# A change to a kernel

A Trainium2 kernel in Tile for eight cores. Each change is traced through the code before it is run; then its result is given, and at the end why.

## The inputs

From the reference program:

~~~python
D_MODEL = 1024
BATCH = 1
SEQ = 1024
DEPTH = 1
GRID_W = 64
CTX_LEN = 256
RET_HEADS = 4
RET_DV = D_MODEL // (2 * RET_HEADS)
RET_DK = RET_DV // 2
HG_HEADS = 4
HG_DV = D_MODEL // (2 * HG_HEADS)
HG_DK = HG_DV
RET_QK_W = RET_HEADS * RET_DK
RET_V_W = RET_HEADS * RET_DV
HG_K_W = HG_HEADS * HG_DK
HG_V_W = HG_HEADS * HG_DV
PROJ_WIDTHS = (RET_QK_W, RET_QK_W, RET_V_W, RET_V_W, HG_K_W, HG_K_W, HG_K_W, HG_V_W, HG_V_W)
PROJ_W = sum(PROJ_WIDTHS)
CHUNK = 64
ROPE_BASE = 10000.0
EPS = 1e-6
N_EXPERTS = 32
TOP_K = 4
D_FF = D_MODEL
SWIGLU_LIMIT = 7.0
SWIGLU_ALPHA = 1.702
MOE_BLOCK = 128
kernel_name = "hybrid_retention_hgrn2_moe_dit"
_drawn_inputs = setup_float32
def setup_float32(seed: int = 0) -> dict:
    key = jax.random.key(0)
    ks = jax.random.split(key, 20)
    f32 = jnp.float32
    sd = D_MODEL ** -0.5
    nrm = lambda k, s: jax.random.normal(k, s, f32)
    return {
        "x": nrm(ks[0], (BATCH, SEQ, D_MODEL)),
        "c": nrm(ks[1], (BATCH, D_MODEL)),
        "ctx": nrm(ks[2], (BATCH, CTX_LEN, D_MODEL)),
        "c_ctx": nrm(ks[3], (D_MODEL,)),
        "w_ada": nrm(ks[4], (DEPTH, D_MODEL, 6 * D_MODEL)) * sd,
        "b_ada": nrm(ks[5], (DEPTH, 6 * D_MODEL)) * 0.02,
        "norm_mix_w": 1.0 + 0.02 * nrm(ks[6], (DEPTH, D_MODEL)),
        "norm_ffn_w": 1.0 + 0.02 * nrm(ks[7], (DEPTH, D_MODEL)),
        "w_in": nrm(ks[8], (DEPTH, D_MODEL, PROJ_W)) * sd,
        "w_out": nrm(ks[9], (DEPTH, D_MODEL, D_MODEL)) * sd,
        "hg_lb": nrm(ks[10], (DEPTH + 1, 2, HG_K_W)) * 0.5,
        "hg_norm_w": 1.0 + 0.02 * nrm(ks[11], (DEPTH, HG_DV)),
        "router_w": nrm(ks[12], (DEPTH, D_MODEL, N_EXPERTS)) * sd,
        "router_b": nrm(ks[13], (DEPTH, N_EXPERTS)) * 0.01,
        "w1": nrm(ks[14], (DEPTH, N_EXPERTS, D_MODEL, 2 * D_FF)) * sd,
        "b1": nrm(ks[15], (DEPTH, N_EXPERTS, 2 * D_FF)) * 0.02,
        "w2": nrm(ks[16], (DEPTH, N_EXPERTS, D_FF, D_MODEL)) * (D_FF ** -0.5),
        "b2": nrm(ks[17], (DEPTH, N_EXPERTS, D_MODEL)) * 0.02,
        "norm_final_w": 1.0 + 0.02 * nrm(ks[18], (D_MODEL,)),
    }
def setup_float32(seed=0):
    import zlib
    import numpy as np
    out = dict(_drawn_inputs(seed))
    spreads = {}
    factors = {'hg_lb': 2.714,
     'hg_norm_w': 2.982,
     'router_b': 2.855,
     'b1': 6.587,
     'b2': 8.0,
     'norm_final_w': 2.874}
    for name, (base, spread) in spreads.items():
        noise = np.random.default_rng([zlib.crc32(name.encode()), seed]).standard_normal(out[name].shape)
        drawn = base * np.exp(spread * noise) if base else spread * noise
        out[name] = jnp.asarray(drawn.astype(out[name].dtype))
    for name, factor in factors.items():
        out[name] = (out[name] * factor).astype(out[name].dtype)
    return out
def setup_inputs():
    return {k: jnp.asarray(v).astype(jnp.bfloat16) for k, v in setup_float32(0).items()}
~~~

## The kernel

This version passes the check below. Parts that the changes do not touch are left out, as marked.

~~~python
import contextlib
import numpy as np
import ml_dtypes
import concourse.bass as bass
import concourse.tile as tile
from concourse import mybir
from concourse.kernels.custom_comms.mesh import (
    tile_mesh_allgather_device,
    tile_mesh_alltoall_device,
    tile_mesh_reducescatter_device,
)
BF = mybir.dt.bfloat16
F32 = mybir.dt.float32
I32 = mybir.dt.int32
U16 = mybir.dt.uint16
U32 = mybir.dt.uint32
ACT = mybir.ActivationFunctionType
OP = mybir.AluOpType
AX = mybir.AxisListType
GROUPS = [list(range(8))]
DEBUG = False
P = 128
D = 1024
CAP = 256
BIG = 8192.0
# ... lines 26 to 33 left out
def _tables():
    bf = ml_dtypes.bfloat16
    ident = np.eye(P, dtype=np.float32)
# ... lines 37 to 39 left out
    inv = 10000.0 ** (-np.arange(n_freq, dtype=np.float64) / n_freq)
    t = np.arange(1024)
    row, col = t // 64, t % 64
# ... lines 43 to 57 left out
    cols = np.zeros((8, P, 8), np.float32)
    for pid in range(8):
# ... lines 60 to 64 left out
        dec[pid, :, P:] = np.exp(lg * (np.arange(P) + 1))[None, :]
        cols[pid, :, 0] = np.exp(lg * (127 - np.arange(P))) * 64 ** -0.5
        cols[pid, :, 1] = np.exp(lg * (255 - np.arange(P))) * 64 ** -0.5
        cols[pid, :, 2] = np.exp(lg * 128)
        for j in range(4):
            cols[pid, :, 3 + j] = 4 * pid + j
        cols[pid, :, 7] = pid
    lt = np.triu(np.ones((P, P), np.float32), 1)
    consts = np.concatenate(
        [ident, anti, perm, ksel, lt, np.ones((P, P), np.float32),
         np.tile(np.arange(CAP, dtype=np.float32), (P, 1))], axis=1).astype(bf)
    causal = np.tile(np.triu(np.ones((P, P), np.uint16))[:, None, :], (1, 4, 1))
    meta = np.zeros((P, 64), np.float32)
# ... lines 78 to 83 stand in the diff
    trow = np.zeros((P, 8, 2), np.float32)
    trow[:, :, 0] = np.arange(P)[:, None]
    trow[:, :, 1] = 128 * np.arange(8)[None, :]
    return dict(ia=ia, rope=rope.astype(bf), dec=dec.astype(bf), cols=cols, consts=consts,
                causal=causal, meta=meta, sel2=sel2, trow=trow.astype(bf))
def kernel(tc, ins, outs):
    nc = tc.nc
    pid = nc.partition_id()
    dr = pid % 2
    hd = pid // 2
# ... lines 94 to 100 stand in the diff
        if DEBUG:
            shp = list(ap.shape)
            t = nc.dram_tensor("dbg_" + name, shp, dt)
            nc.sync.dma_start(out=t[tuple(slice(None) for _ in shp)], in_=ap)
    with (
# ... lines 106 to 111 stand in the diff
        def ps16():
            return psum.tile([P, 1024], BF, tag="ps", name="psb")
        cst = keep.tile([P, 6 * P + CAP], BF, name="cst")
        nc.sync.dma_start(out=cst[:], in_=T["consts"][:, :])
        ident, anti, perm, ksel, ltri, ones = (cst[:, i * P:(i + 1) * P] for i in range(6))
        iota = cst[:, 6 * P:6 * P + CAP]
        cols = keep.tile([P, 8], F32, name="cols")
        nc.sync.dma_start(out=cols[:], in_=T["cols"][bass.ds(pid, 1)].rearrange("o p c -> (o p) c"))
        meta = keep.tile([P, 64], F32, name="meta")
# ... lines 121 to 127 stand in the diff
            ee = bass.ds(e, 1)
# ... lines 129 to 134 stand in the diff
            with tc.sbuf_pool(name="p1", bufs=1) as pa:
# ... lines 136 to 143 stand in the diff
                ia = pa.tile([P, P], BF, name="ia")
# ... lines 145 to 151 stand in the diff
                        j = i - 2
                        src = ins["x"][0, bass.ds(j * P + dr * ((7 - 2 * j) * P), P), :]
                    nc.sync.dma_start(out=xt[:], in_=src)
                    xs.append(xt)
# ... lines 156 to 159 left out
                for o, n, off in wcols:
                    nc.sync.dma_start(
                        out=wt[:, :, o:o + n],
                        in_=ins["w_in"][0, :, bass.ds(off, n)].rearrange("(k p) n -> p k n", p=P))
                nw = pa.tile([P, 8], BF, name="nw")
                with nc.allow_non_contiguous_dma(reason="column layout of a vector"):
                    nc.sync.dma_start(out=nw[:], in_=ins["norm_mix_w"][0, :].rearrange("(k p) -> p k", p=P))
                    hlb = pa.tile([P, 2], BF, name="hlb")
                    for i in range(2):
                        nc.sync.dma_start(
                            out=hlb[:, i:i + 1],
                            in_=ins["hg_lb"][i, bass.ds(dr, 1), bass.ds(hd * 128, 128)].rearrange("o p -> p o"))
                    hgn = mix.tile([P, 1], BF, name="hgn")
                    nc.sync.dma_start(out=hgn[:], in_=ins["hg_norm_w"][:, :].rearrange("o p -> p o"))
                rope = base.tile([P, 2, 1024], BF, name="rope")
                nc.sync.dma_start(out=rope[:], in_=T["rope"][bass.ds(dr, 1)].rearrange("o p a t -> (o p) a t"))
                dec = base.tile([P, 256], BF, name="dec")
                nc.sync.dma_start(out=dec[:], in_=T["dec"][bass.ds(pid, 1)].rearrange("o p c -> (o p) c"))
                causal = base.tile([P, 4, P], U16, name="causal")
                nc.sync.dma_start(out=causal[:], in_=T["causal"][:, :, :])
                zero = pa.tile([P, D], BF, name="zero")
# ... lines 181 to 186 stand in the diff
                nc.scalar.activation(out=ce[:], in_=ctf, func=ACT.Exp, scale=-1.0)
                nc.vector.tensor_scalar(ce[:], ce[:], 1.0, None, OP.add)
                nc.vector.reciprocal(ce[:], ce[:])
                cs = pa.tile([P, 2, 8], BF, name="cs")
                nc.vector.tensor_tensor(cs[:].rearrange("p a k -> p (a k)"), ce[:], ctf, OP.mult)
                mine = pa.tile([2, 768], F32, name="mine")
                for j in range(2):
                    pt = ps32()
                    for k in range(8):
                        nc.tensor.matmul(pt[:2, :384], cs[:, :, k], wada[:, k, j * 384:(j + 1) * 384],
                                         start=k == 0, stop=k == 7)
                    nc.vector.tensor_tensor(mine[:, j * 384:(j + 1) * 384], pt[:2, :384],
                                            bada[:, j * 384:(j + 1) * 384], OP.add)
# ... lines 200 to 203 left out
                idf = pa.tile([16, 16], F32, name="idf")
# ... lines 205 to 208 left out
                pv = pt[:, 0:32].rearrange("p (w a) -> p a w", w=2)
                sh1 = pa.tile([P, 8, 2], F32, name="sh1")
                a1 = pa.tile([P, 8, 2], F32, name="a1")
                nc.vector.tensor_copy(sh1[:], pv[:, 0:8, :])
                nc.vector.tensor_scalar(a1[:], pv[:, 8:16, :], 1.0, None, OP.add)
                nc.vector.tensor_tensor(a1[:], a1[:], nw[:].unsqueeze(2).to_broadcast([P, 8, 2]), OP.mult)
                lbc = base.tile([P, 4], F32, name="lbc")
                nc.vector.tensor_tensor(lbc[:, 0:1], hlb[:, 1:2], hlb[:, 0:1], OP.subtract)
                nc.scalar.activation(out=lbc[:, 0:1], in_=lbc[:, 0:1], func=ACT.Exp)
                nc.vector.tensor_scalar(lbc[:, 0:1], lbc[:, 0:1], 1.0, None, OP.add)
                nc.vector.reciprocal(lbc[:, 0:1], lbc[:, 0:1])
                nc.vector.tensor_scalar(lbc[:, 0:1], lbc[:, 0:1], LB_FLOOR, None, OP.max)
                nc.vector.tensor_scalar(lbc[:, 1:2], lbc[:, 0:1], -1.0, 1.0, OP.mult, OP.add)
                nc.vector.tensor_scalar(lbc[:, 2:3], lbc[:, 1:2], -1.0, None, OP.mult)
                ss = pa.tile([P, 10], F32, name="ss")
# ... lines 224 to 235 stand in the diff
                    jrs = []
                    for c in range(c0, c0 + nch):
                        jr = pa.tile([P, P], BF, name="jr", tag="jr", bufs=4)
                        nc.vector.tensor_scalar(jr[:], ia[:], rs[:, c:c + 1], None, OP.mult)
                        jrs.append(jr)
                    w = 1 if gi == 0 else 0
                    n = nch * P
                    for k in range(8):
                        pt = ps32()
                        for q, c in enumerate(range(c0, c0 + nch)):
# ... lines 246 to 248 left out
                        if k % 2:
                            nc.scalar.activation(out=dst, in_=pt[:, :n], func=ACT.Identity,
                                                 scale=a1[:, k, w:w + 1], bias=sh1[:, k, w:w + 1])
# ... lines 252 to 289 left out
            mix2 = ctx.enter_context(tc.sbuf_pool(name="mix2", bufs=1, reuse_waits="tile"))
            wout = mix2.tile([P, 8, D], BF, name="wout")
            nc.sync.dma_start(out=wout[:], in_=ins["w_out"][0].rearrange("(k p) n -> p k n", p=P))
            with tc.sbuf_pool(name="p2", bufs=1, reuse_waits="tile") as pa:
                qkr = pa.tile([P, 1280], BF, name="qkr")
                for i in range(2):
                    pt = ps32()
                    nc.tensor.matmul(pt[:], perm, qk[:, 256 + i * 512:768 + i * 512], start=True, stop=True)
                    rt = pa.tile([P, 512], BF, name="rt", tag="rt", bufs=2)
# ... lines 299 to 421 left out
                for c in range(8):
# ... lines 423 to 427 left out
                    po = ps32()
# ... lines 429 to 432 left out
                    nc.vector.tensor_copy(send[:, bass.ds(slot[c], 1), 0:256].rearrange("p o f -> p (o f)"), po[:, 0:256])
                    if c < 7:
                        pk = ps32()
                        nc.tensor.matmul(pk[:64, 0:P], ktok[:, 2 + c, :], vt[:, 2 + c, 0:P], start=True, stop=True)
                        pk2 = ps32()
                        nc.tensor.matmul(pk2[:, 0:P], khT[:, 2 + c, :], vt[:, 2 + c, P:2 * P], start=True, stop=True)
                        nc.vector.scalar_tensor_tensor(sr[:], sr[:], cols[:64, 2:3], pk[:64, 0:P], OP.mult, OP.add)
# ... lines 440 to 445 stand in the diff
                nff = pb.tile([P, D], BF, name="nff")
                nc.sync.dma_start(out=nff[:], in_=ins["norm_ffn_w"][0:1, :].partition_broadcast(P))
                rw = pb.tile([P, 8, 32], BF, name="rw")
                nc.sync.dma_start(out=rw[:], in_=ins["router_w"][0].rearrange("(k p) e -> p k e", p=P))
                rb = pb.tile([P, 32], BF, name="rb")
                nc.sync.dma_start(out=rb[:], in_=ins["router_b"][0:1, :].partition_broadcast(P))
                def row(t, v):
                    nc.sync.dma_start(out=t[:], in_=ada_rows[0:1, v * D:(v + 1) * D].partition_broadcast(P))
                g1r = pb.tile([P, D], F32, name="g1r")
                sh2r = pb.tile([P, D], F32, name="sh2r")
                a2r = pb.tile([P, D], F32, name="a2r")
                row(g1r, 2)
# ... lines 458 to 470 left out
                pg = ps32()
# ... lines 472 to 491 left out
                for j in range(2):
                    js = slice(j * 512, (j + 1) * 512)
                    py = ps32()
                    for k in range(8):
                        nc.tensor.matmul(py[:], mT[:, k, :], wout[:, k, js], start=k == 0, stop=k == 7)
                    nc.vector.tensor_tensor(hlat[:, js], py[:], g1r[:, js], OP.mult)
                    nc.vector.tensor_tensor(hlat[:, js], hlat[:, js], xo[:, js], OP.add)
                    jk = pb.tile([P, 512], BF, name="jk", tag="jk", bufs=2)
                    nc.scalar.activation(out=jk[:], in_=hlat[:, js], func=ACT.Square, accum_out=hs2[:, j:j + 1])
                rs2 = pb.tile([P, 1], F32, name="rs2")
                nc.vector.tensor_tensor(rs2[:], hs2[:, 0:1], hs2[:, 1:2], OP.add)
                nc.scalar.activation(out=rs2[:], in_=rs2[:], func=ACT.Ln, scale=1.0 / D, bias=epsc[:])
                nc.scalar.activation(out=rs2[:], in_=rs2[:], func=ACT.Exp, scale=-0.5)
                vf = pb.tile([P, D], F32, name="vf")
                v = pb.tile([P, D], BF, name="v")
# ... lines 507 to 512 stand in the diff
                vT = pb.tile([P, 8, P], BF, name="vT")
                nc.scalar.copy(vT[:].rearrange("p k t -> p (k t)"), pt[:])
                pl = ps32()
                for k in range(8):
                    nc.tensor.matmul(pl[:, 0:32], vT[:, k, :], rw[:, k, :], start=k == 0, stop=k == 7)
                lg = pb.tile([P, 32], F32, name="lg")
                nc.vector.tensor_tensor(lg[:], pl[:, 0:32], rb[:], OP.add)
                dbg("lg", lg[:])
                m8 = pb.tile([P, 8], F32, name="m8")
                nc.vector.max(m8[:], lg[:])
                lm = pb.tile([P, 32], F32, name="lm")
                nm = pb.tile([P, 1], F32, name="nm")
                nc.vector.tensor_scalar(nm[:], m8[:, 0:1], -1.0, None, OP.mult)
                nc.scalar.activation(out=lm[:], in_=lg[:], func=ACT.Exp, bias=nm[:])
                gs = pb.tile([P, 1], F32, name="gs")
                ge = pb.tile([P, 32], F32, name="ge")
                nc.vector.scalar_tensor_tensor(ge[:], lg[:], m8[:, 3:4], lm[:], OP.is_ge, OP.mult, accum_out=gs[:])
# ... lines 530 to 708 stand in the diff
                js = slice(j * 512, (j + 1) * 512)
                t4 = pe.tile([P, 512], F32, name="t4", tag="t4", bufs=2)
                nc.vector.tensor_tensor(t4[:], g2r[:, js], yown[:, js], OP.mult)
                nc.vector.tensor_tensor(hlat[:, js], hlat[:, js], t4[:], OP.add)
                jk = pe.tile([P, 512], BF, name="jk", tag="jkc", bufs=2)
                nc.scalar.activation(out=jk[:], in_=hlat[:, js], func=ACT.Square, accum_out=fs[:, j:j + 1])
            fr = pe.tile([P, 1], F32, name="fr")
            nc.vector.tensor_tensor(fr[:], fs[:, 0:1], fs[:, 1:2], OP.add)
            nc.scalar.activation(out=fr[:], in_=fr[:], func=ACT.Ln, scale=1.0 / D, bias=epsc[:])
            nc.scalar.activation(out=fr[:], in_=fr[:], func=ACT.Exp, scale=-0.5)
            nc.vector.scalar_tensor_tensor(fo[:], hlat[:], fr[:], nfw[:], OP.mult, OP.mult)
            fall = pe.tile([P, 8, D], BF, name="fall")
            tile_mesh_allgather_device(tc, fall[:], fo[:], "R p f -> S p R f", replica_groups=GROUPS)
            nc.sync.dma_start(out=outs[0][0].rearrange("(r p) f -> p r f", r=8), in_=fall[:])
~~~

## The check

Each version is built for the chip and then run in the instruction-level simulator with its race detector on. The run must end, and the outputs must be finite and agree with the reference within bounds. A version can fail by a data race, a semaphore race, a deadlock, NaN or inf, wrong values, a read of memory that it has not written, or a refusal by the build. The simulator fills memory that was never written with NaN and refuses most reads of bytes that still belong to an earlier tile. Tile gives a tile its slot at its first write; tiles of one tag take their slots in the order in which the code first writes them, while other ready work may be reordered; a deadlock over slots is found when the kernel is built.

## Change 1, to the kernel above

~~~diff
--- before.py
+++ after.py
@@ -78,6 +78,7 @@
     meta[:, 0:32] = np.arange(32)[None, :]
     meta[:, 32] = np.arange(P)
     meta[:, 33] = 1024 + np.arange(P)
+    meta[:, 34] = -(1024 + np.arange(P))
     sel2 = np.zeros((2, P + 2), np.float32)
     sel2[0, :P] = 1.0
     sel2[:, P:] = np.eye(2)
@@ -94,7 +95,7 @@
     T = {k: nc.inline_tensor(v, name="tab_" + k) for k, v in _tables().items()}
     w1, w2 = ins["w1"], ins["w2"]
     part = nc.dram_tensor("moe_part", [1024 + P, D], BF)
-    vall_d = nc.dram_tensor("v_all", [1024, D], BF)
+    vall_d = nc.dram_tensor("v_all", [1024 + P, D], BF)
     ada_d = nc.dram_tensor("ada_all", [2, 8, 768], F32)
     ada_rows = ada_d[:, :, :].rearrange("w r f -> w (r f)")
     def dbg(name, ap, dt=F32):
@@ -106,6 +107,7 @@
         tc.sbuf_pool(name="keep", bufs=1) as keep,
         tc.sbuf_pool(name="wring", bufs=2) as wring,
         tc.psum_pool(name="psum", bufs=8) as psum,
+        contextlib.ExitStack() as stack,
     ):
         def ps32(shape=None):
             return psum.tile([P, 512], F32, tag="ps", name="ps")
@@ -121,7 +123,6 @@
         nc.sync.dma_start(out=meta[:], in_=T["meta"][:, :])
         trow = keep.tile([P, 8, 2], BF, name="trow")
         nc.sync.dma_start(out=trow[:], in_=T["trow"][:, :, :])
-        hlat = keep.tile([P, D], F32, name="hlat")
         def load_w(e, pool):
             a = pool.tile([P, 8, 2048], BF, tag="w1", name="w1t")
             b = pool.tile([P, 8, 1024], BF, tag="w2", name="w2t")
@@ -129,6 +130,8 @@
             nc.sync.dma_start(out=a[:], in_=w1[0, ee].rearrange("o (k p) f -> p (o k) f", p=P))
             nc.sync.dma_start(out=b[:], in_=w2[0, ee].rearrange("o (k p) f -> p (o k) f", p=P))
             return a, b
+        late_ctx = contextlib.ExitStack()
+        stack.enter_context(late_ctx)
         with tc.sbuf_pool(name="mix", bufs=1) as mix, contextlib.ExitStack() as ctx:
             recv = mix.tile([P, 8, 384], BF, name="recv")
             base = ctx.enter_context(tc.sbuf_pool(name="base", bufs=1))
@@ -136,8 +139,8 @@
                 ct = pa.tile([P, 2, 8], BF, name="ct")
                 nc.sync.dma_start(out=ct[:, 0, :], in_=ins["c"][0, :].rearrange("(p k) -> p k", p=P))
                 nc.sync.dma_start(out=ct[:, 1, :], in_=ins["c_ctx"][:].rearrange("(p k) -> p k", p=P))
-                wada = pa.tile([P, 8, 768], BF, name="wada")
-                nc.sync.dma_start(out=wada[:], in_=ins["w_ada"][0].rearrange("(p k) n -> p k n", p=P))
+                wada = pa.tile([P, 8, 1280], BF, name="wada", tag="wu")[:, :, 0:768]
+                nc.sync.dma_start(out=wada, in_=ins["w_ada"][0].rearrange("(p k) n -> p k n", p=P))
                 bada = pa.tile([2, 768], BF, name="bada")
                 for i in range(2):
                     nc.sync.dma_start(out=bada[i:i + 1, :], in_=ins["b_ada"][:, :])
@@ -145,7 +148,7 @@
                 nc.sync.dma_start(out=ia[:], in_=T["ia"][bass.ds(dr, 1)].rearrange("o p c -> (o p) c"))
                 xs = []
                 for i in range(10):
-                    xt = pa.tile([P, D], BF, name="xt", tag="xt", bufs=6)
+                    xt = pa.tile([P, D], BF, name="xt", tag="xt", bufs=8)
                     if i < 2:
                         src = ins["ctx"][0, bass.ds(i * P + dr * ((1 - 2 * i) * P), P), :]
                     else:
@@ -181,6 +184,7 @@
                 nc.vector.memset(zero[:], 0.0)
                 for i in range(9):
                     nc.sync.dma_start(out=part[i * P:(i + 1) * P, :], in_=zero[:])
+                nc.sync.dma_start(out=vall_d[1024:1024 + P, :], in_=zero[:])
                 wts = [load_w(4 * pid + i, wring) for i in range(2)]
                 ce = pa.tile([P, 16], F32, name="ce")
                 ctf = ct[:].rearrange("p a k -> p (a k)")
@@ -224,12 +228,12 @@
                 rs = pa.tile([P, 10], F32, name="rs")
                 epsc = keep.tile([P, 1], F32, name="epsc")
                 nc.vector.memset(epsc[:], EPS)
-                uT = pa.tile([P, 8, 1280], BF, name="uT")
+                uT = pa.tile([P, 8, 1280], BF, name="uT", tag="wu")
                 groups = [(0, 2), (2, 4), (6, 4)]
                 for gi, (c0, nch) in enumerate(groups):
                     sl = slice(c0, c0 + nch)
                     for c in range(c0, c0 + nch):
-                        junk = pa.tile([P, D], BF, name="junk", tag="junk", bufs=2)
+                        junk = pa.tile([P, D], BF, name="junk", tag="junk", bufs=1)
                         nc.scalar.activation(out=junk[:], in_=xs[c][:], func=ACT.Square, accum_out=ss[:, c:c + 1])
                     nc.scalar.activation(out=rs[:, sl], in_=ss[:, sl], func=ACT.Ln, scale=1.0 / D, bias=epsc[:])
                     nc.scalar.activation(out=rs[:, sl], in_=rs[:, sl], func=ACT.Exp, scale=-0.5)
@@ -440,6 +444,8 @@
                         nc.vector.scalar_tensor_tensor(sh[:], sh[:], dcy[:, c:c + 1], pk2[:, 0:P], OP.mult, OP.add)
                 dbg("send", send[:], BF)
                 tile_mesh_alltoall_device(tc, recv[:], send[:], "R p S f -> S p R f", replica_groups=GROUPS)
+            late = late_ctx.enter_context(tc.sbuf_pool(name="late", bufs=1, side="right", reuse_waits="tile"))
+            hlat = late.tile([P, D], F32, name="hlat")
             with tc.sbuf_pool(name="pb", bufs=1) as pb:
                 xo = pb.tile([P, D], BF, name="xo")
                 nc.sync.dma_start(out=xo[:], in_=ins["x"][0, bass.ds(pid * P, P), :])
@@ -507,6 +513,7 @@
                 nc.vector.scalar_tensor_tensor(vf[:], hlat[:], rs2[:], a2r[:], OP.mult, OP.mult)
                 nc.vector.tensor_tensor(v[:], vf[:], sh2r[:], OP.add)
                 dbg("v", v[:], BF)
+                tile_mesh_allgather_device(tc, vall_d[0:1024, :], v[:], "R p f -> S (R p) f", replica_groups=GROUPS)
                 pt = ps16()
                 for k in range(8):
                     nc.tensor.transpose(pt[:, k * P:(k + 1) * P], v[:, k * P:(k + 1) * P], ident)
@@ -530,179 +537,279 @@
                 nc.vector.reciprocal(gs[:], gs[:])
                 gmine = pb.tile([P, 32], F32, name="gmine")
                 nc.vector.tensor_scalar(gmine[:], ge[:], gs[:], None, OP.mult)
-                gall = keep.tile([P, 8, 32], F32, name="gall")
-                tile_mesh_allgather_device(tc, gall[:], gmine[:], "R p f -> S p R f", replica_groups=GROUPS)
-                tile_mesh_allgather_device(tc, vall_d[:, :], v[:], "R p f -> S (R p) f", replica_groups=GROUPS)
-                dbg("gall", gall[:])
+                idf32 = pb.tile([P, P], F32, name="idf32")
+                nc.vector.tensor_copy(idf32[:], ident)
+                ptg = ps32()
+                nc.tensor.transpose(ptg[:32, 0:P], gmine[:], idf32[:])
+                gmT = pb.tile([32, P], F32, name="gmT")
+                nc.vector.tensor_copy(gmT[:], ptg[:32, 0:P])
+                gT = late.tile([32, 8, P], F32, name="gT")
+                tile_mesh_allgather_device(tc, gT[:], gmT[:], "R p f -> S p R f", replica_groups=GROUPS, stream="gate")
+                gh = pb.tile([32, 2, P], BF, name="gh")
+                nc.vector.tensor_copy(gh[:, 0, :], gmT[:])
+                nc.vector.tensor_tensor(gh[:, 1, :], gmT[:], gh[:, 0, :], OP.subtract)
+                b2t = pb.tile([32, D], BF, name="b2t")
+                nc.sync.dma_start(out=b2t[:], in_=ins["b2"][0])
+                g2r = late.tile([P, D], F32, name="g2r")
+                row(g2r, 5)
+                for j in range(2):
+                    js = slice(j * 512, (j + 1) * 512)
+                    pq = ps32()
+                    for z in range(2):
+                        nc.tensor.matmul(pq[:], gh[:, z, :], b2t[:, js], start=z == 0, stop=z == 1)
+                    t5 = pb.tile([P, 512], F32, name="t5", tag="t5", bufs=2)
+                    nc.vector.tensor_tensor(t5[:], pq[:], g2r[:, js], OP.mult)
+                    nc.vector.tensor_tensor(hlat[:, js], hlat[:, js], t5[:], OP.add)
         with (
             tc.sbuf_pool(name="wring2", bufs=1) as wring2,
             tc.sbuf_pool(name="pc", bufs=1) as pc,
         ):
             wts.append(load_w(4 * pid + 2, wring2))
             wts.append(load_w(4 * pid + 3, wring))
-            gflat = gall[:].rearrange("p b e -> p (b e)")
-            mk = pc.tile([P, 8, 32], F32, name="mk")
-            mkf = mk[:].rearrange("p b e -> p (b e)")
-            nc.vector.tensor_scalar(mkf, gflat, 0.0, None, OP.is_gt)
+            NL = CAP // P
+            br = pc.tile([64, P], BF, name="br")
+            nc.sync.dma_start(out=br[:], in_=ins["b1"][0, bass.ds(4 * pid, 4), :].rearrange("o (a p) -> (o a) p", p=P))
+            bc4 = pc.tile([P, 4, 16], F32, name="bc4")
+            pt = ps16()
+            nc.tensor.transpose(pt[:, 0:64], br[:], ident[:64, :64])
+            nc.vector.tensor_copy(bc4[:].rearrange("p e a -> p (e a)"), pt[:, 0:64])
+            nc.vector.tensor_scalar(bc4[:, :, 8:16], bc4[:, :, 8:16], 1.0, None, OP.add)
+            gbuf, lbuf, sbuf_, acts = [], [], [], []
+            for i in range(2):
+                for lst, nm in ((gbuf, "g"), (lbuf, "l"), (sbuf_, "s")):
+                    t = pc.tile([P, 2, CAP], BF, name=f"{nm}{i}")
+                    nc.gpsimd.memset(t[:], 0.0)
+                    lst.append(t)
+            rhs = pc.tile([P, 5, 8, 6], BF, name="rhs")
+            nc.gpsimd.memset(rhs[:], 0.0)
+            for i in range(5):
+                nc.gpsimd.tensor_copy(rhs[:, i, :, 0:2], trow[:])
+                nc.gpsimd.memset(rhs[:, i, :, 4:5], 1.0)
+            idf = pc.tile([32, 32], F32, name="idf2")
+            nc.gpsimd.tensor_copy(idf[:], ident[:32, :32])
+            oho = pc.tile([P, 32], F32, name="oho")
+            pg = ps32()
+            for i in range(8):
+                nc.tensor.transpose(pg[:, i * 32:(i + 1) * 32], gT[:, i, :], idf[:])
             mkb = pc.tile([P, 8, 32], BF, name="mkb")
-            nc.vector.tensor_copy(mkb[:].rearrange("p b e -> p (b e)"), mkf)
-            mc = pc.tile([P, 9, 32], BF, name="mc")
-            nc.vector.memset(mc[:, 0, :], 0.0)
-            for i in range(8):
-                nc.vector.tensor_tensor(mc[:, i + 1, :], mc[:, i, :], mkb[:, i, :], OP.add)
+            nc.vector.tensor_scalar(mkb[:].rearrange("p b e -> p (b e)"), pg[:, 0:256], 0.0, None, OP.is_gt)
+            gall = pc.tile([P, 8, 32], F32, name="gall")
+            nc.scalar.copy(gall[:].rearrange("p b e -> p (b e)"), pg[:, 0:256])
+            inv = pc.tile([P, 8, 32], F32, name="inv")
+            nc.vector.tensor_scalar(inv[:].rearrange("p b e -> p (b e)"), pg[:, 0:256], 0.0, BIG, OP.is_le, OP.mult)
             pp = ps32()
-            nc.tensor.matmul(pp[:, 0:256], ltri, mkb[:].rearrange("p b e -> p (b e)"), start=True, stop=False)
-            nc.tensor.matmul(pp[:, 0:256], ones, mc[:, 0:8, :].rearrange("p b e -> p (b e)"), start=False, stop=True)
-            pcn = ps32()
-            nc.tensor.matmul(pcn[:, 0:32], ones, mc[:, 8, :], start=True, stop=True)
-            posm = pc.tile([P, 8, 32], F32, name="posm")
-            nc.vector.scalar_tensor_tensor(posm[:].rearrange("p b e -> p (b e)"), mkf, -BIG, pp[:, 0:256], OP.mult, OP.add)
+            nc.tensor.matmul(pp[:, 0:256], ltri, mkb[:].rearrange("p b e -> p (b e)"), start=True, stop=False,
+                             skip_group_check=True)
+            nc.tensor.matmul(pp[:, 256:288], ones, mkb[:, 0, :], start=True, stop=False, skip_group_check=True)
+            nc.tensor.matmul(pp[:, 32:256], ones, mkb[:, 0:1, :].to_broadcast([P, 7, 32]), start=False, stop=False,
+                             skip_group_check=True)
+            for i in range(1, 8):
+                nc.tensor.matmul(pp[:, 32 * i + 32:288], ones, mkb[:, i:i + 1, :].to_broadcast([P, 8 - i, 32]),
+                                 start=False, stop=i == 7, skip_group_check=True)
+            posb = pc.tile([P, 8, 32], F32, name="posb")
+            nc.vector.tensor_tensor(posb[:].rearrange("p b e -> p (b e)"), inv[:].rearrange("p b e -> p (b e)"),
+                                    pp[:, 0:256], OP.add)
             cnt = pc.tile([P, 32], F32, name="cnt")
-            nc.vector.tensor_copy(cnt[:], pcn[:, 0:32])
-            nov = pc.tile([P, 32], F32, name="nov")
-            tmp = pc.tile([P, 32], F32, name="tmp")
-            nc.vector.tensor_scalar(nov[:], cnt[:], float(CAP), None, OP.is_gt)
-            for q in range(2, 1024 // CAP):
-                nc.vector.tensor_scalar(tmp[:], cnt[:], float(CAP * q), None, OP.is_gt)
-                nc.vector.tensor_tensor(nov[:], nov[:], tmp[:], OP.add)
-            on32 = pc.tile([P, 32], F32, name="on32")
-            nc.vector.memset(on32[:], 1.0)
-            oend = pc.tile([P, 32], F32, name="oend")
-            nc.vector.tensor_tensor_scan(oend[:], on32[:], nov[:], 0.0, OP.mult, OP.add)
-            obase = pc.tile([P, 32], F32, name="obase")
-            nc.vector.tensor_tensor(obase[:], oend[:], nov[:], OP.subtract)
-            totov = pc.tile([P, 1], I32, name="totov")
-            nc.vector.tensor_copy(totov[:], oend[:, 31:32])
-            def onehot_own(i):
-                oh = pc.tile([P, 32], F32, name="oh", tag="oh", bufs=2)
-                nc.vector.tensor_scalar(oh[:], meta[:, 0:32], cols[:, 3 + i:4 + i], None, OP.is_equal)
-                off = pc.tile([P, 1], F32, name="off", tag="off", bufs=2)
-                nc.vector.memset(off[:], BIG)
-                return oh, off
-            def onehot_ov(base):
-                o = pc.tile([P, 1], F32, name="oid", tag="oid", bufs=2)
-                nc.vector.tensor_scalar(o[:], cols[:, 7:8], float(base), None, OP.add)
-                oh = pc.tile([P, 32], F32, name="oh", tag="oh", bufs=2)
-                nc.vector.tensor_scalar(tmp[:], obase[:], o[:], None, OP.is_le)
-                nc.vector.scalar_tensor_tensor(oh[:], oend[:], o[:], tmp[:], OP.is_gt, OP.mult)
-                st = pc.tile([P, 2], F32, name="st", tag="st", bufs=2)
-                t2 = pc.tile([P, 32], F32, name="t2", tag="t2", bufs=2)
-                nc.vector.tensor_scalar(t2[:], obase[:], -1.0, o[:], OP.mult, OP.add)
-                nc.vector.tensor_scalar(t2[:], t2[:], 1.0, None, OP.add)
-                nc.vector.tensor_tensor(t2[:], t2[:], oh[:], OP.mult)
-                nc.vector.tensor_reduce(st[:, 0:1], t2[:], AX.X, OP.add)
-                off = pc.tile([P, 1], F32, name="off", tag="off", bufs=2)
-                nc.vector.tensor_scalar(off[:], st[:, 0:1], -float(CAP), BIG, OP.mult, OP.add)
-                nc.vector.tensor_tensor(t2[:], oh[:], meta[:, 0:32], OP.mult)
-                nc.vector.tensor_reduce(st[:, 1:2], t2[:], AX.X, OP.add)
-                ei = pc.tile([P, 1], I32, name="ei", tag="ei", bufs=2)
-                nc.vector.tensor_copy(ei[:], st[:, 1:2])
-                return oh, off, ei
-            def lists(oh, off):
-                t3 = pc.tile([P, 8, 32], F32, name="t3", tag="t3", bufs=1)
-                ohb = oh[:].unsqueeze(1).to_broadcast([P, 8, 32])
-                rp = pc.tile([P, 8], F32, name="rp", tag="rp", bufs=2)
-                gc = pc.tile([P, 8], F32, name="gc", tag="gc", bufs=2)
-                nc.vector.tensor_tensor(t3[:], posm[:], ohb, OP.mult)
-                nc.vector.tensor_reduce(rp[:], t3[:], AX.X, OP.add)
-                nc.vector.tensor_scalar(rp[:], rp[:], off[:], None, OP.add)
-                nc.vector.tensor_tensor(t3[:], gall[:], ohb, OP.mult)
-                nc.vector.tensor_reduce(gc[:], t3[:], AX.X, OP.add)
-                rhs = pc.tile([P, 8, 5], BF, name="rhs", tag="rhs", bufs=2)
-                nc.vector.tensor_copy(rhs[:, :, 0:2], trow[:])
-                nc.vector.tensor_copy(rhs[:, :, 2], gc[:])
-                nc.vector.tensor_tensor(rhs[:, :, 3], gc[:], rhs[:, :, 2], OP.subtract)
-                nc.vector.memset(rhs[:, :, 4], 1.0)
+            nc.scalar.copy(cnt[:], pp[:, 256:288])
+            rp4 = pc.tile([P, 8, 4], F32, name="rp4")
+            nc.vector.tensor_copy(rp4[:], posb[:, :, bass.ds(4 * pid, 4)])
+            gc4 = pc.tile([P, 4, 8], F32, name="gc4")
+            nc.vector.tensor_copy(gc4[:].rearrange("p e b -> p b e"), gall[:, :, bass.ds(4 * pid, 4)])
+            nc.vector.tensor_copy(rhs[:, 0:4, :, 2], gc4[:])
+            nc.vector.tensor_tensor(rhs[:, 0:4, :, 3], gc4[:], rhs[:, 0:4, :, 2], OP.subtract)
+            nf = pc.tile([P, 16], F32, name="nf")
+            ni = pc.tile([P, 16], I32, name="ni")
+            nc.vector.tensor_scalar(nf[:, 0:4], cnt[:, bass.ds(4 * pid, 4)], 1.0, float(CAP), OP.max, OP.min)
+            nc.vector.tensor_scalar(nf[:, 4:8], nf[:, 0:4], float(P), 511.0, OP.is_gt, OP.mult)
+            nc.vector.tensor_scalar(nf[:, 4:8], nf[:, 4:8], 1.0, None, OP.add)
+            nc.vector.tensor_copy(ni[:, 0:8], nf[:, 0:8])
+            CE = [mybir.EngineType.PE, mybir.EngineType.DVE, mybir.EngineType.Activation]
+            def lists(i, cols_):
                 sel = pc.tile([P, 8, CAP], BF, name="sel", tag="sel", bufs=2)
                 for bl in range(8):
-                    nc.vector.tensor_scalar(sel[:, bl, :], iota, rp[:, bl:bl + 1], None, OP.is_equal)
-                out = []
-                for hf in range(CAP // P):
-                    pi = ps32()
+                    nc.vector.tensor_scalar(sel[:, bl, :], iota, cols_[bl], None, OP.is_equal)
+                pi = ps32()
+                for hf in range(NL):
                     for bl in range(8):
-                        nc.tensor.matmul(pi[:, 0:5], sel[:, bl, hf * P:(hf + 1) * P], rhs[:, bl, :],
+                        nc.tensor.matmul(pi[:, hf * 6:hf * 6 + 6], sel[:, bl, hf * P:(hf + 1) * P], rhs[:, i, bl, :],
                                          start=bl == 0, stop=bl == 7)
-                    li = pc.tile([P, 8], F32, name="li", tag="li", bufs=4)
-                    nc.vector.tensor_copy(li[:, 0:5], pi[:, 0:5])
-                    nc.vector.tensor_tensor(li[:, 5:6], li[:, 0:1], li[:, 1:2], OP.add)
-                    nc.vector.tensor_tensor(li[:, 2:3], li[:, 2:3], li[:, 3:4], OP.add)
-                    nc.vector.tensor_scalar(li[:, 6:7], li[:, 4:5], -1.0, 1.0, OP.mult, OP.add)
-                    nc.vector.scalar_tensor_tensor(li[:, 6:7], li[:, 6:7], meta[:, 33:34], li[:, 5:6], OP.mult, OP.add)
-                    ix = pc.tile([P, 2], I32, name="ix", tag="ix", bufs=4)
-                    nc.vector.tensor_copy(ix[:], li[:, 5:7])
-                    out.append((li, ix))
-                return out
-            def bias_cols(e):
-                br = pc.tile([16, P], BF, name="br", tag="br", bufs=2)
-                nc.gpsimd.dma_start(out=br[:], in_=ins["b1"][0, bass.ds(e, 1), :].rearrange("o (a p) -> (o a) p", p=P))
-                b2r = pc.tile([1, D], BF, name="b2r", tag="b2r", bufs=2)
-                nc.gpsimd.dma_start(out=b2r[:], in_=ins["b2"][0, bass.ds(e, 1), :])
-                pt = ps16()
-                nc.tensor.transpose(pt[:, 0:16], br[:], ident[:16, :16])
-                bc = pc.tile([P, 16], F32, name="bc", tag="bc", bufs=2)
-                nc.vector.tensor_copy(bc[:], pt[:, 0:16])
-                return bc, b2r
-            def chunk(e, oh, off, wt_):
-                w1t, w2t = wt_
-                bc, b2r = bias_cols(e)
-                ls = lists(oh, off)
+                li = pc.tile([P, NL, 3], F32, name="li", tag="li", bufs=3)
+                nc.vector.tensor_reduce(li[:].rearrange("p h a -> p (h a)"),
+                                        pi[:, 0:6 * NL].rearrange("p (h two) -> p h two", two=2), AX.X, OP.add)
+                tr = pc.tile([P, NL], F32, name="tr", tag="tr", bufs=2)
+                nc.vector.tensor_scalar(tr[:], li[:, :, 2], meta[:, 34:35], meta[:, 33:34], OP.mult, OP.add)
+                ix = pc.tile([P, NL], I32, name="ix", tag="ix", bufs=5)
+                nc.vector.tensor_tensor(ix[:], li[:, :, 0], tr[:], OP.add)
+                xgs = []
+                for hf in range(NL):
+                    xg = pc.tile([P, D], BF, name="xg", tag="xg", bufs=4)
+                    nc.gpsimd.indirect_dma_start(out=xg[:], out_offset=None, in_=vall_d[:, :],
+                                                 in_offset=bass.IndirectOffsetOnAxis(ap=ix[:, hf:hf + 1].bitcast(U32), axis=0))
+                    xgs.append(xg)
+                gcol = pc.tile([P, NL], F32, name="gcol", tag="gcol", bufs=5)
+                nc.scalar.copy(gcol[:], li[:, :, 1])
+                return gcol, ix, xgs
+            def shapes(i, n, n2):
+                regs = {}
+                for eng, kinds in ((nc.tensor, (0, 1)), (nc.vector, (0,)), (nc.scalar, (0, 1))):
+                    for kd in kinds:
+                        r = eng.shape_register(2 * i + kd)
+                        eng.move_shape([r], [((1, n if kd == 0 else n2),)])
+                        regs[(eng, kd)] = r
+                return regs
+            def transposed(xgs):
                 xT = pc.tile([P, 8, CAP], BF, name="xT", tag="xT", bufs=2)
-                for hf, (li, ix) in enumerate(ls):
-                    xg = pc.tile([P, D], BF, name="xg", tag="xg", bufs=2)
-                    nc.gpsimd.indirect_dma_start(out=xg[:], out_offset=None, in_=vall_d[:, :],
-                                                 in_offset=bass.IndirectOffsetOnAxis(ap=ix[:, 0:1].bitcast(U32), axis=0))
+                for hf, xg in enumerate(xgs):
                     pt = ps16()
                     for k in range(8):
                         nc.tensor.transpose(pt[:, k * P:(k + 1) * P], xg[:, k * P:(k + 1) * P], ident)
-                    nc.scalar.copy(xT[:, :, hf * P:(hf + 1) * P], pt[:].rearrange("p (k t) -> p k t", k=8))
+                    pv = pt[:].rearrange("p (k t) -> p k t", k=8)
+                    nc.scalar.copy(xT[:, 0:4, hf * P:(hf + 1) * P], pv[:, 0:4])
+                    nc.vector.tensor_copy(xT[:, 4:8, hf * P:(hf + 1) * P], pv[:, 4:8])
+                return xT
+            def ffn(bc, gcol, ix, xT, wt_, regs):
+                w1t, w2t = wt_
+                rt, rv, ra = regs[(nc.tensor, 0)], regs[(nc.vector, 0)], regs[(nc.scalar, 0)]
                 act = pc.tile([P, 8, CAP], BF, name="act", tag="act", bufs=2)
                 for f in range(8):
+                    h, b = f % 2, (f // 2) % 2
                     pgl = ps32()
                     for z in range(2):
+                        o = pgl[:, z * CAP:(z + 1) * CAP].shape_from_register(rt)
                         for k in range(8):
-                            nc.tensor.matmul(pgl[:, z * CAP:(z + 1) * CAP],
-                                             w1t[:, k, z * D + f * P:z * D + (f + 1) * P], xT[:, k, :],
-                                             start=k == 0, stop=k == 7)
-                    g = pc.tile([P, CAP], F32, name="g", tag="g", bufs=2)
-                    l = pc.tile([P, CAP], F32, name="l", tag="l", bufs=2)
-                    s = pc.tile([P, CAP], F32, name="s", tag="s", bufs=2)
-                    nc.vector.tensor_scalar(g[:], pgl[:, 0:CAP], bc[:, f:f + 1], 7.0, OP.add, OP.min)
-                    nc.scalar.activation(out=s[:], in_=g[:], func=ACT.Sigmoid, scale=1.702)
-                    nc.vector.tensor_scalar(l[:], pgl[:, CAP:2 * CAP], bc[:, 8 + f:9 + f], 7.0, OP.add, OP.min)
-                    nc.vector.tensor_scalar(l[:], l[:], -7.0, 1.0, OP.max, OP.add)
-                    nc.vector.tensor_tensor(g[:], g[:], s[:], OP.mult)
-                    nc.vector.tensor_tensor(act[:, f, :], g[:], l[:], OP.mult)
-                for hf, (li, ix) in enumerate(ls):
-                    ys = pc.tile([P, D], BF, name="ys", tag="ys", bufs=2)
+                            nc.tensor.matmul(o, w1t[:, k, z * D + f * P:z * D + (f + 1) * P],
+                                             xT[:, k, :].shape_from_register(rt), start=k == 0, stop=k == 7)
+                    g, l, s = gbuf[b], lbuf[b], sbuf_[b]
+                    nc.vector.tensor_scalar(g[:, h, :].shape_from_register(rv), pgl[:, 0:CAP].shape_from_register(rv),
+                                            bc[:, f:f + 1], 7.0, OP.add, OP.min)
+                    nc.scalar.activation(out=s[:, h, :].shape_from_register(ra), in_=g[:, h, :].shape_from_register(ra),
+                                         func=ACT.Sigmoid, scale=1.702)
+                    nc.vector.tensor_scalar(l[:, h, :].shape_from_register(rv), pgl[:, CAP:2 * CAP].shape_from_register(rv),
+                                            bc[:, 8 + f:9 + f], 8.0, OP.add, OP.min)
+                    if h == 1:
+                        fl = lambda t: t[:].rearrange("p h n -> p (h n)")
+                        a2 = act[:, f - 1:f + 1, :].rearrange("p h n -> p (h n)")
+                        nc.vector.scalar_tensor_tensor(a2, fl(l), -6.0, fl(g), OP.max, OP.mult)
+                        nc.vector.tensor_tensor(a2, a2, fl(s), OP.mult)
+                for hf in range(NL):
+                    ys = pc.tile([P, D], BF, name="ys", tag="ys", bufs=3)
                     for j in range(2):
                         js = slice(j * 512, (j + 1) * 512)
                         py = ps32()
-                        nc.tensor.matmul(py[:], ones[0:1, :], b2r[:, js], start=True, stop=False)
+                        dyn = (lambda ap, eng: ap.shape_from_register(regs[(eng, 1)])) if hf else (lambda ap, eng: ap)
                         for f in range(8):
-                            nc.tensor.matmul(py[:], act[:, f, hf * P:(hf + 1) * P], w2t[:, f, js],
-                                             start=False, stop=f == 7)
-                        nc.scalar.activation(out=ys[:, js], in_=py[:], func=ACT.Copy, scale=li[:, 2:3])
+                            nc.tensor.matmul(dyn(py[:], nc.tensor), act[:, f, hf * P:(hf + 1) * P],
+                                             dyn(w2t[:, f, js], nc.tensor), start=f == 0, stop=f == 7)
+                        nc.scalar.activation(out=dyn(ys[:, js], nc.scalar), in_=dyn(py[:], nc.scalar), func=ACT.Copy,
+                                             scale=gcol[:, hf:hf + 1])
                     nc.gpsimd.indirect_dma_start(out=part[:, :],
-                                                 out_offset=bass.IndirectOffsetOnAxis(ap=ix[:, 1:2].bitcast(U32), axis=0),
+                                                 out_offset=bass.IndirectOffsetOnAxis(ap=ix[:, hf:hf + 1].bitcast(U32), axis=0),
                                                  in_=ys[:], in_offset=None, compute_op=OP.add)
-            oh4, off4, ei4 = onehot_ov(0)
-            e_ov = nc.values_load(ei4[0:1, 0:1], min_val=0, max_val=31)
+            tmp = pc.tile([P, 32], F32, name="tmp")
+            nov = pc.tile([P, 32], F32, name="nov")
+            on32 = pc.tile([P, 32], F32, name="on32")
+            nc.gpsimd.memset(on32[:], 1.0)
+            oend = pc.tile([P, 32], F32, name="oend")
+            obase = pc.tile([P, 32], F32, name="obase")
+            totov = pc.tile([P, 1], I32, name="totov")
+            rank = pc.tile([P, 1], F32, name="rank")
+            def overflow_tables():
+                nc.vector.tensor_scalar(nov[:], cnt[:], float(CAP), None, OP.is_gt)
+                for q in range(2, 1024 // CAP):
+                    nc.vector.tensor_scalar(tmp[:], cnt[:], float(CAP * q), None, OP.is_gt)
+                    nc.vector.tensor_tensor(nov[:], nov[:], tmp[:], OP.add)
+                nc.vector.tensor_tensor_scan(oend[:], on32[:], nov[:], 0.0, OP.mult, OP.add)
+                nc.vector.tensor_tensor(obase[:], oend[:], nov[:], OP.subtract)
+                nc.vector.tensor_copy(totov[:], oend[:, 31:32])
+                ld = pc.tile([P, 8], F32, name="ld")
+                own = pc.tile([P, 4], F32, name="own")
+                r8 = pc.tile([P, 8], F32, name="r8")
+                nc.vector.tensor_scalar(tmp[:], cnt[:], float(CAP), None, OP.min)
+                nc.vector.tensor_reduce(ld[:], tmp[:].rearrange("p (r e) -> p r e", e=4), AX.X, OP.add)
+                nc.vector.scalar_tensor_tensor(ld[:], ld[:], 8.0, meta[:, 0:8], OP.mult, OP.add)
+                nc.vector.tensor_copy(own[:, 0:1], ld[:, bass.ds(pid, 1)])
+                nc.vector.tensor_scalar(r8[:], ld[:], own[:, 0:1], None, OP.is_lt)
+                nc.vector.tensor_reduce(rank[:], r8[:], AX.X, OP.add)
+            def overflow(base):
+                o = pc.tile([P, 1], F32, name="oid", tag="oid", bufs=1)
+                nc.vector.tensor_scalar(o[:], rank[:], float(base), None, OP.add)
+                oh = pc.tile([P, 32], F32, name="oh", tag="oh", bufs=1)
+                nc.vector.tensor_scalar(tmp[:], obase[:], o[:], None, OP.is_le)
+                nc.vector.scalar_tensor_tensor(oh[:], oend[:], o[:], tmp[:], OP.is_gt, OP.mult)
+                st = pc.tile([P, 4], F32, name="st", tag="st", bufs=1)
+                t2 = pc.tile([P, 32], F32, name="t2", tag="t2", bufs=1)
+                nc.vector.tensor_tensor(t2[:], oh[:], meta[:, 0:32], OP.mult)
+                nc.vector.tensor_reduce(st[:, 0:1], t2[:], AX.X, OP.add)
+                nc.vector.tensor_copy(ni[:, 10:11], st[:, 0:1])
+                nc.vector.tensor_scalar(t2[:], obase[:], -1.0, o[:], OP.mult, OP.add)
+                nc.vector.scalar_tensor_tensor(t2[:], t2[:], 1.0, oh[:], OP.add, OP.mult)
+                nc.vector.tensor_reduce(st[:, 1:2], t2[:], AX.X, OP.add)
+                nc.vector.tensor_scalar(st[:, 1:2], st[:, 1:2], float(CAP), None, OP.mult)
+                nc.vector.tensor_tensor(t2[:], oh[:], cnt[:], OP.mult)
+                nc.vector.tensor_reduce(st[:, 2:3], t2[:], AX.X, OP.add)
+                nc.vector.tensor_tensor(st[:, 2:3], st[:, 2:3], st[:, 1:2], OP.subtract)
+                nc.vector.tensor_scalar(nf[:, 8:9], st[:, 2:3], 1.0, float(CAP), OP.max, OP.min)
+                nc.vector.tensor_scalar(nf[:, 9:10], nf[:, 8:9], float(P), 511.0, OP.is_gt, OP.mult)
+                nc.vector.tensor_scalar(nf[:, 9:10], nf[:, 9:10], 1.0, None, OP.add)
+                nc.vector.tensor_copy(ni[:, 8:10], nf[:, 8:10])
+                sm = pc.tile([P, 1], F32, name="sm", tag="sm", bufs=1)
+                nc.vector.tensor_reduce(sm[:], oh[:], AX.X, OP.add)
+                nc.vector.tensor_scalar(sm[:], sm[:], -BIG, BIG, OP.mult, OP.add)
+                nc.vector.tensor_tensor(st[:, 1:2], sm[:], st[:, 1:2], OP.subtract)
+                t3 = pc.tile([P, 8, 32], F32, name="t3", tag="t3", bufs=1)
+                ohb = oh[:].unsqueeze(1).to_broadcast([P, 8, 32])
+                rp = pc.tile([P, 8], F32, name="rp", tag="rp", bufs=1)
+                gc = pc.tile([P, 8], F32, name="gc", tag="gc", bufs=1)
+                nc.vector.tensor_tensor(t3[:], posb[:], ohb, OP.mult)
+                nc.vector.tensor_reduce(rp[:], t3[:], AX.X, OP.add)
+                nc.vector.tensor_scalar(rp[:], rp[:], st[:, 1:2], None, OP.add)
+                nc.vector.tensor_tensor(t3[:], gall[:], ohb, OP.mult)
+                nc.vector.tensor_reduce(gc[:], t3[:], AX.X, OP.add)
+                nc.vector.tensor_copy(rhs[:, 4, :, 2], gc[:])
+                nc.vector.tensor_tensor(rhs[:, 4, :, 3], gc[:], rhs[:, 4, :, 2], OP.subtract)
+                e = nc.values_load(ni[0:1, 10:11], min_val=0, max_val=31)
+                n = nc.values_load(ni[0:1, 8:9], engines=CE, min_val=1, max_val=CAP)
+                n2 = nc.values_load(ni[0:1, 9:10], engines=CE, min_val=1, max_val=512)
+                regs = shapes(4, n, n2)
+                w = load_w(e, wring)
+                bro = pc.tile([16, P], BF, name="bro", tag="bro", bufs=1)
+                nc.sync.dma_start(out=bro[:], in_=ins["b1"][0, bass.ds(e, 1), :].rearrange("o (a p) -> (o a) p", p=P))
+                pt = ps16()
+                nc.tensor.transpose(pt[:, 0:16], bro[:], ident[:16, :16])
+                bc = pc.tile([P, 16], F32, name="bco", tag="bco", bufs=1)
+                nc.vector.tensor_copy(bc[:], pt[:, 0:16])
+                nc.vector.tensor_scalar(bc[:, 8:16], bc[:, 8:16], 1.0, None, OP.add)
+                ls = lists(4, [rp[:, bl:bl + 1] for bl in range(8)])
+                return bc, w, regs, ls
+            def own_list(i):
+                ls = lists(i, [rp4[:, bl, i:i + 1] for bl in range(8)])
+                n = nc.values_load(ni[0:1, i:i + 1], engines=CE, min_val=1, max_val=CAP)
+                n2 = nc.values_load(ni[0:1, 4 + i:5 + i], engines=CE, min_val=1, max_val=512)
+                return ls, shapes(i, n, n2)
+            L = [own_list(0), own_list(1)]
+            xts = [transposed(L[0][0][2])]
+            ov = None
             for i in range(4):
-                oh, off = onehot_own(i)
-                chunk(4 * pid + i, oh, off, wts[i])
-            chunk(e_ov, oh4, off4, load_w(e_ov, wring))
+                if i < 3:
+                    if i < 2:
+                        L.append(own_list(i + 2))
+                    xts.append(transposed(L[i + 1][0][2]))
+                if i == 2:
+                    overflow_tables()
+                    ov = overflow(0)
+                (gcol, ix, _), regs = L[i]
+                ffn(bc4[:, i, :], gcol, ix, xts[i], wts[i], regs)
+            bc, w, regs, (gcol, ix, xgs) = ov
+            ffn(bc, gcol, ix, transposed(xgs), w, regs)
             tot = nc.values_load(totov[0:1, 0:1], min_val=0, max_val=32)
             with tc.If(tot > 8):
-                oh5, off5, ei5 = onehot_ov(8)
-                e_ov2 = nc.values_load(ei5[0:1, 0:1], min_val=0, max_val=31)
-                chunk(e_ov2, oh5, off5, load_w(e_ov2, wring))
+                bc, w, regs, (gcol, ix, xgs) = overflow(8)
+                ffn(bc, gcol, ix, transposed(xgs), w, regs)
         with tc.sbuf_pool(name="pe", bufs=1) as pe:
             yown = pe.tile([P, D], BF, name="yown")
             tile_mesh_reducescatter_device(tc, yown[:], part[0:1024, :], "R (S p) f -> S p f", replica_groups=GROUPS)
             nfw = pe.tile([P, D], BF, name="nfw")
             nc.sync.dma_start(out=nfw[:], in_=ins["norm_final_w"][:].unsqueeze(0).partition_broadcast(P))
-            g2r = pe.tile([P, D], F32, name="g2r")
-            nc.sync.dma_start(out=g2r[:], in_=ada_rows[0:1, 5 * D:6 * D].partition_broadcast(P))
             fs = pe.tile([P, 2], F32, name="fs")
             fo = pe.tile([P, D], BF, name="fo")
             for j in range(2):
~~~

### Trace

1. Hunks in order.
- `meta[:, 34] = -(1024 + p)`; `vall_d` grows to 1152 rows; an ExitStack is added after `psum`.
- `hlat` leaves `keep` for `late` (right side), opened before `pb`.
- `wada` and `uT` share tag `wu` at 20480 B; `xt` goes 6 to 8 slots, `junk` 2 to 1.
- Rows 1024..1151 of `vall_d` get zeros.
- The `v` gather moves up; gates are transposed and gathered into `gT`; the b2 term goes into `hlat` in `pb`.
- Routing is rewritten: `pp` in one bank, `posb`, `cnt`, `rp4`, `gc4`, `nf`, `ni`.
- Lists, FFN and overflow are rewritten with shape registers; `ys` has 3 slots, `xg` 4.
- `pe` loses its `g2r` load.

2. Tag `wu`. Does `uT` overwrite `wada` early? The tag has one slot, so the first write of `uT` waits for the release of `wada`. Its last readers are the `mine` matmuls, which precede `a1`, and the `uT` evacuations need `a1`. No cycle.

3. `vall_d` rows 1024..1151. An empty list slot has count 0, so its index is `0 + 1024 + p`, at most 1151. The writer is `nc.sync.dma_start(out=vall_d[1024:1024 + P, :], in_=zero[:])`. Closed for count 0. For count 1 the term is `-(1024+p) + (1024+p) = 0` and the index is the token. The formula is valid only for counts 0 and 1.

4. Gates. `gmine` [128,32] is transposed against f32 `idf32` to `ptg[:32, 0:P]`, copied and gathered. In `pc`, eight transposes of `gT[:, i, :]` against a 32x32 identity fill `pg[:, 0:256]` as (block, expert). These are f32 and nothing accumulates, so a bank-wide clear is harmless. The b2 term uses `gh` in two bf16 parts, with K=32 on both operands. `hlat` was fully written by the `j` loop over `py`, before the add. Sound.

5. Prefix sums, all in `pp`, one bank of 512 f32 columns, M=128, hence all four quadrants. By hand:
- MM1: `pp[:, 0:256], ltri, ... start=True`. Bits of the bank cleared, columns 0..255 written with within-block ranks, bits 0..255 set.
- MM2: `pp[:, 256:288], ones, mkb[:, 0, :], start=True`. What does this second start clear? The Trainium skill's PSUM page states that a first_mm matmul clears the written bits of the whole 2 KiB bank across the quadrants written, whichever bytes it writes, and leaves the data. So bits 0..255 become clear; only 256..287 are set.
- MM3: `pp[:, 32:256], ones, mkb[:, 0:1, :]`, start=False. Bits 32..255 are clear, so it overwrites instead of adding. The `ltri` ranks of blocks 1..7 are gone.
- Loop i=1: columns 64..287, bits set, adds. i=4: columns 160..287, adds. i=7: columns 256..287, adds; `cnt` is right.
Could a different order save it? TensorE matmuls complete in program order, and both touch the same tile. `skip_group_check=True` only turns off a check. The finding stands: for blocks 1..7 `pp` holds only the count from earlier blocks, identical for every token of the block.

6. Consequence. `posb = inv + pp`, so in block b all tokens of an expert share one position S_b. The mean is 1024*4/32 = 128 tokens per expert, about 16 per block. In `lists`, `sel[:, bl, S_b]` has about 16 ones, and the list matmul sums them. Take block 1, S_1 = 16, 16 tokens: `li[..., 0]` is about 16*(64+128) = 3072, and the count is 16. Then `tr = 16*(-(1024+16)) + 1040 = -15600`, and `ix` is about -12500. Block 7, S_7 near 112: about 16*960 = 15360, and `tr` = -15*1136 = -17040, giving about -1680. Blocks 1..7 all tend negative.

7. Is a negative index caught? `ix[:, hf:hf + 1].bitcast(U32)` makes it near 4.29e9, and the call `nc.gpsimd.indirect_dma_start(out=xg[:], ..., in_=vall_d[:, :]` passes no bound. `vall_d` has 1152 rows. The gather's index therefore lies far outside the tensor, before any FFN work. The scatter to `part` uses the same `ix`. If an implementation ignored such rows, the values would be wrong, since those tokens get no expert output.

8. Space during `pc`. Rings: 3*49152 = 147456. `late`: 12288. Visible `keep`: about 2400. `pc` in 32 B units: g/l/s 6144, sel 8192, xg 8192, xT 8192, act 8192, ys 6144, then `gall`, `inv`, `posb` and `t3` 4096, and the rest about 4300, so about 53440. The sum is about 215600 against 208 KiB = 212992. That is some 2.6 KB over the approximate usable figure, yet under 224 KiB of active memory. The skill calls 208 KiB approximate, so this is a possible build refusal, not a proven one.

9. Partial `ys`. With n at most 128, `n2` is 1, so `dyn(ys[:, js], ...)` writes columns 0 and 512 only, while the scatter reads `ys[:]`. On correct lists these rows land in `part` rows 1024 and up, outside the reduce-scatter. It is still a read of bytes that this tile did not write. At least one expert must have a count of 128 or less, since 32 counts sum to 4096. A second fault of the same class, later than step 7.

10. Slots and waits. `load_w(4 * pid + 3, wring)` waits for expert 0's weights while `br` sits after it on sync; `br` is ready work and may go ahead, so ffn 0 can finish. `ix` and `gcol` have 5 slots for the five lists traced before the `If`. `xT` with 2: xts[2] is first written after ffn 0. The overflow weights take expert 1's slot, and ffn 1 is traced earlier. No cycle.

11. Dynamic columns. `act` reads all of g, l and s; `nc.gpsimd.memset(t[:], 0.0)` covers all six before partial writes, so stale columns stay finite. `pgl` and `py` are read only over the register extent that was written. The min 8, max -6 form equals the old clamp plus one. Sound.

12. Weighing. The second `start=True` in `pp` is certain on every schedule and first shows as indirect row indices outside `vall_d`. The `ys` read is the same class, later. Wrong values would be the result if such rows were dropped, and a build refusal over space is possible. The forecast is an out-of-bounds access in the first list gathers.

Verdict before the run: it reads memory that it has not written, or goes out of bounds (chance of passing: 14 in 100).

### Result

The version was refused by the build.

~~~text
ValueError: Not enough space for pool "pc" with 52.1875 kb per partition, max_allocated=0 in MemoryType.SB. There was 49.5 kb per partition left
Pool allocated at kernel.py:565
~~~

## Trying a fix

Step 8 found this: its 53440 bytes for `pc` are the message's 52.1875 kb; 49.5 kb (50688) were left, so 2752 must go. `inv` can share `posb`, and `ys` can return to two slots. Step 5's second `start=True` in `pp` is mended too.

~~~diff
--- before.py
+++ after.py
@@ -596,10 +596,12 @@
             gall = pc.tile([P, 8, 32], F32, name="gall")
             nc.scalar.copy(gall[:].rearrange("p b e -> p (b e)"), pg[:, 0:256])
-            inv = pc.tile([P, 8, 32], F32, name="inv")
-            nc.vector.tensor_scalar(inv[:].rearrange("p b e -> p (b e)"), pg[:, 0:256], 0.0, BIG, OP.is_le, OP.mult)
+            posb = pc.tile([P, 8, 32], F32, name="posb")
+            nc.vector.tensor_scalar(posb[:].rearrange("p b e -> p (b e)"), pg[:, 0:256], 0.0, BIG, OP.is_le, OP.mult)
             pp = ps32()
-            nc.tensor.matmul(pp[:, 0:256], ltri, mkb[:].rearrange("p b e -> p (b e)"), start=True, stop=False,
+            nc.tensor.matmul(pp[:, 0:288], ones, gbuf[0][:].rearrange("p h n -> p (h n)")[:, 0:288], start=True, stop=False,
                              skip_group_check=True)
-            nc.tensor.matmul(pp[:, 256:288], ones, mkb[:, 0, :], start=True, stop=False, skip_group_check=True)
+            nc.tensor.matmul(pp[:, 0:256], ltri, mkb[:].rearrange("p b e -> p (b e)"), start=False, stop=False,
+                             skip_group_check=True)
+            nc.tensor.matmul(pp[:, 256:288], ones, mkb[:, 0, :], start=False, stop=False, skip_group_check=True)
             nc.tensor.matmul(pp[:, 32:256], ones, mkb[:, 0:1, :].to_broadcast([P, 7, 32]), start=False, stop=False,
                              skip_group_check=True)
@@ -607,6 +609,5 @@
                 nc.tensor.matmul(pp[:, 32 * i + 32:288], ones, mkb[:, i:i + 1, :].to_broadcast([P, 8 - i, 32]),
                                  start=False, stop=i == 7, skip_group_check=True)
-            posb = pc.tile([P, 8, 32], F32, name="posb")
-            nc.vector.tensor_tensor(posb[:].rearrange("p b e -> p (b e)"), inv[:].rearrange("p b e -> p (b e)"),
+            nc.vector.tensor_tensor(posb[:].rearrange("p b e -> p (b e)"), posb[:].rearrange("p b e -> p (b e)"),
                                     pp[:, 0:256], OP.add)
             cnt = pc.tile([P, 32], F32, name="cnt")
@@ -693,5 +694,5 @@
                         nc.vector.tensor_tensor(a2, a2, fl(s), OP.mult)
                 for hf in range(NL):
-                    ys = pc.tile([P, D], BF, name="ys", tag="ys", bufs=3)
+                    ys = pc.tile([P, D], BF, name="ys", tag="ys", bufs=2)
                     for j in range(2):
                         js = slice(j * 512, (j + 1) * 512)
~~~

Dropping `inv` frees 1024 bytes and one `ys` slot 2048, so `pc` needs 50368 of 50688. In `pp`, a zero matmul over all 288 columns is now the only start, so every later one adds and the ranks survive. Two `ys` slots form no cycle, since each scatter follows its own writes. The hidden risk is step 9: with `n2` equal to 1, the scatter reads `ys` columns that were not written. Chance of passing: 52 in 100.

The patched version deadlocked.

~~~text
concourse.bass_interp.DeadlockException: Deadlock detected!
Tile w1t_1165 (needed by I-1167, InstDMACopy from kernel.py::130) is waiting for a slot of tag 'w1' of pool 'wring' (bufs=2); all of that tag's slots are held by w1t_191, w1t_195.
If the tiles on a line above must be live at the same time, raise bufs= for their tag or give some of them another tag.
Core 0, ins I-1168, InstDMACopy from kernel.py::131 deadlocked waiting for instruction I-1167, InstDMACopy from kernel.py::130 to start in instruction I-1168
Core 0, ins I-1170, InstDMACopy from kernel.py::571 deadlocked waiting for instruction I-1168, InstDMACopy from kernel.py::131 to start in instruction I-1170
Core 0, ins I-1173, InstMatmult from kernel.py::574 deadlocked waiting for instruction I-1170, InstDMACopy from kernel.py::571 to complete in instruction I-1173
[cut]
~~~

### A second try, on top of the first

The space refusal is gone; a deadlock that it hid now shows, against step 10. I-1167 and I-1168 are the two weight loads of `load_w`, here likely `load_w(4 * pid + 3, wring)`. They wait for a `w1` slot of `wring`, whose two slots the message gives to w1t_191 and w1t_195, experts 0 and 1. The `br` load, I-1170, stands behind I-1168 on the sync queue, and its transpose, I-1173, waits for it. `bc4` comes from that transpose, the FFN of expert 0 needs `bc4`, and that FFN must finish before a slot is free. The message is cut there. The change moved the bias load from `nc.gpsimd` to `nc.sync`. It needs a queue without the blocked load, so gpsimd is restored; weight prefetch keeps its place. Step 9's partial `ys` is mended by a memset.

~~~diff
--- before.py
+++ after.py
@@ -569,5 +569,5 @@
             NL = CAP // P
             br = pc.tile([64, P], BF, name="br")
-            nc.sync.dma_start(out=br[:], in_=ins["b1"][0, bass.ds(4 * pid, 4), :].rearrange("o (a p) -> (o a) p", p=P))
+            nc.gpsimd.dma_start(out=br[:], in_=ins["b1"][0, bass.ds(4 * pid, 4), :].rearrange("o (a p) -> (o a) p", p=P))
             bc4 = pc.tile([P, 4, 16], F32, name="bc4")
             pt = ps16()
@@ -695,4 +695,6 @@
                 for hf in range(NL):
                     ys = pc.tile([P, D], BF, name="ys", tag="ys", bufs=2)
+                    if hf:
+                        nc.gpsimd.memset(ys[:], 0.0)
                     for j in range(2):
                         js = slice(j * 512, (j + 1) * 512)
~~~

Expert 0's biases no longer queue behind a load that waits for expert 0. The overflow bias `bro` still follows a weight load on sync, but that load waits only for expert 1, whose FFN is traced earlier and does not need `bro`. The memset gives the scatter fully written rows and costs no space. It waits on Pool for an older scatter, already issued, so no cycle forms. The remaining risk is an unseen fault in shape registers or overflow. Chance of passing: 66 in 100.

The patched version passed the check.

The runs confirm both faults: the first try removed the space refusal, and with `br` on gpsimd the deadlock is gone. The patch cures them, though it was not run on a chip. It gives up the third `ys` slot and waits for a memset of `ys`. The `pp` and memset hunks, which no run tested alone, are not proven. Issuing expert 3's load after `br` was another place. "That load waits only for expert 1" is false: on sync it also follows expert 3's load, which waits for expert 0.

## Why change 1 failed

The build counts SBUF bytes per partition and refuses a pool larger than what the open pools leave. The Trainium skill's SBUF page gives the basis: 224 KiB less 16 KiB for DMA descriptors. Before the change two slots each for `xg` and `ys` kept `pc` smaller. The change also leaves less for `pc`: beside `hlat`, which moves over from `keep`, `late` holds `gT` and `g2r`, 8192 bytes more, while apart from `hlat` only the 1024 bytes of `gall` leave `keep`. The 53440 bytes would have fitted without that.

The second fault is one of queue order. A load that waits for a slot holds back the DMAs behind it on its queue that have to start after it, as the message shows for I-1170 behind I-1168, even when they need no slot of that tag. If one of them feeds the work that must free the slot, nothing can proceed. Before the change the loads of `b1` and `b2` in `bias_cols` went through `nc.gpsimd`, so a blocked weight load on sync could not hold them.

On a chip. The build refuses this version, so no program exists and nothing reaches a chip.

The trace in hindsight. Step 8 formed the right sum and then set it aside: "a possible build refusal, not a proven one". It treated 208 KiB as soft and compared the total with 224 KiB as well. `nc.gpsimd.indirect_dma_start` issues DMAs of the kind that use the descriptor scratch. The printed `keep`, `late` and weight tiles leave at most 50848 B, so the overrun was visible before the run. Step 12 then ranked this last, although a build refusal precedes every event at run time.

Step 10 saw `br` behind the weight load and dismissed it: "`br` is ready work and may go ahead". The second run showed that it does not, so "No cycle" was wrong. Reordering is possible, but a trace may not rely on it to break a cycle without checking whether the ready load has to start after the waiting one, as it does here.

The second `start=True` in `pp` (steps 5 to 7) and the partial `ys` read of step 9 were never reached by a run with those lines unmended. The patched version has one start over all 288 columns and a memset before the partial write.

To carry over. When a change grows a pool, or what stays open beside it, add every live pool in bytes against 208 KiB (224 less the 16 KiB descriptor scratch), and rank a sum above that as a build refusal ahead of any run-time fault. When it moves a load to another queue, check that no load in front of it there waits for a slot that only work depending on the moved load can free.
